# A change to a kernel

A Trainium2 kernel in Tile. Each change is traced through the code before it is run; then its result is given, and at the end why.

## The inputs

From the reference program:

~~~python
D_MODEL = 1024
BATCH = 1
SEQ = 256
DEPTH = 2
D_MIX = D_MODEL
D_POOL = D_MIX // 2
D_HGRN = D_MIX - D_POOL
POOL_WINDOWS = (2, 4, 8, 16)
N_POOL_GROUPS = len(POOL_WINDOWS)
POOL_GROUP_DIM = D_POOL // N_POOL_GROUPS
HGRN_HEADS = 4
HGRN_HEAD_DIM = D_HGRN // HGRN_HEADS
CHUNK = 64
D_IN = D_POOL + 4 * D_HGRN
D_FF = ((8 * D_MODEL // 3 + 127) // 128) * 128
ALPHA = (2.0 * DEPTH) ** 0.25
BETA = (8.0 * DEPTH) ** -0.25
LN_EPS = 1e-5
RMS_EPS = 1e-6
kernel_name = "macaron_pool_hgrn2_deepnorm_hybrid"
_drawn_inputs = setup_inputs
def setup_inputs(seed: int = 0) -> dict:
    key = jax.random.key(seed)
    ks = jax.random.split(key, 16)
    nrm = jax.random.normal
    f32 = jnp.float32
    x = nrm(ks[0], (BATCH, SEQ, D_MODEL), f32)
    w_in = nrm(ks[1], (DEPTH, D_MODEL, D_IN), f32) * D_MODEL ** -0.5
    pool_w = nrm(ks[2], (DEPTH, N_POOL_GROUPS, POOL_GROUP_DIM, POOL_GROUP_DIM), f32) * POOL_GROUP_DIM ** -0.5
    pool_scale = 1.0 + 0.02 * nrm(ks[3], (DEPTH, D_POOL), f32)
    lb_param = 0.5 * nrm(ks[4], (DEPTH, D_HGRN), f32)
    hgrn_norm_g = 1.0 + 0.02 * nrm(ks[5], (DEPTH, HGRN_HEAD_DIM), f32)
    w_out = nrm(ks[6], (DEPTH, D_MIX, D_MODEL), f32) * (D_MIX ** -0.5 * BETA)
    ffn1_gate = nrm(ks[7], (DEPTH, D_MODEL, D_FF), f32) * D_MODEL ** -0.5
    ffn1_up = nrm(ks[8], (DEPTH, D_MODEL, D_FF), f32) * D_MODEL ** -0.5
    ffn1_down = nrm(ks[9], (DEPTH, D_FF, D_MODEL), f32) * (D_FF ** -0.5 * BETA)
    ffn2_gate = nrm(ks[10], (DEPTH, D_MODEL, D_FF), f32) * D_MODEL ** -0.5
    ffn2_up = nrm(ks[11], (DEPTH, D_MODEL, D_FF), f32) * D_MODEL ** -0.5
    ffn2_down = nrm(ks[12], (DEPTH, D_FF, D_MODEL), f32) * (D_FF ** -0.5 * BETA)
    ln_g = 1.0 + 0.02 * nrm(ks[13], (DEPTH, 3, D_MODEL), f32)
    ln_b = 0.02 * nrm(ks[14], (DEPTH, 3, D_MODEL), f32)
    return {"x": x, "w_in": w_in, "pool_w": pool_w, "pool_scale": pool_scale, "lb_param": lb_param,
            "hgrn_norm_g": hgrn_norm_g, "w_out": w_out, "ffn1_gate": ffn1_gate, "ffn1_up": ffn1_up,
            "ffn1_down": ffn1_down, "ffn2_gate": ffn2_gate, "ffn2_up": ffn2_up, "ffn2_down": ffn2_down,
            "ln_g": ln_g, "ln_b": ln_b}
def setup_inputs(seed=0):
    import zlib
    import numpy as np
    out = dict(_drawn_inputs(seed))
    spreads = {}
    factors = {'pool_scale': 8.0, 'hgrn_norm_g': 8.0}
    for name, (base, spread) in spreads.items():
        noise = np.random.default_rng([zlib.crc32(name.encode()), seed]).standard_normal(out[name].shape)
        drawn = base * np.exp(spread * noise) if base else spread * noise
        out[name] = __import__('jax').numpy.asarray(drawn.astype(out[name].dtype))
    for name, factor in factors.items():
        out[name] = (out[name] * factor).astype(out[name].dtype)
    return out
~~~

## The kernel

This version passes the check below.

~~~python
from contextlib import ExitStack
import numpy as np
import concourse.bass as bass
import concourse.tile as tile
from concourse import mybir
from concourse.masks import make_identity
from concourse._compat import with_exitstack
F32 = mybir.dt.float32
F32R = mybir.dt.float32r
U8 = mybir.dt.uint8
AF = mybir.ActivationFunctionType
ALU = mybir.AluOpType
PSUM = bass.MemoryType.PSUM
P = 128
D = 1024
S = 256
DEPTH = 2
KT = D // P
DFF = 2816
GW = 256
NG = DFF // GW
NB = 5
NH = 4
ET = 1024
ALPHA = (2.0 * DEPTH) ** 0.25
LN_EPS = 1e-5
RMS_EPS = 1e-6
S32, FAR, S128, M128, M32, S8, M8, ODD = 0, 128, 224, 320, 512, 704, 832, 1024
WINDOWS = (2, 4, 8, 16)
PAD = 16
WOUT_ORDER = (4, 5, 6, 7, 0, 1, 2, 3)
TINY = 2.0 ** -60
NEG = -1e30
RAW, NW, NX, ND = 5, 8, 2, 6
AHEAD, BEHIND = 100, 400
PINNED, STARTED = 4, 4
HT = 6
WARM = 14
class Later:
    def __init__(self):
        self.clock, self.count, self.queue = 0, 0, []
    def __call__(self, slots, fn):
        self.queue.append((self.clock + slots, self.count, fn))
        self.count += 1
    def run(self, until):
        while self.queue:
            item = min(self.queue, key=lambda q: q[:2])
            if item[0] > until:
                return
            self.queue.remove(item)
            item[2]()
    def tick(self):
        self.clock += 1
        self.run(self.clock)
    def wait(self, ready):
        while not ready():
            item = min(self.queue, key=lambda q: q[:2])
            self.queue.remove(item)
            item[2]()
@with_exitstack
def trunk(ctx: ExitStack, tc: tile.TileContext, t, out: bass.AP):
    nc = tc.nc
    pool = lambda name, bufs, **kw: ctx.enter_context(tc.tile_pool(name=name, bufs=bufs, **kw))
    cp = pool("const", 1)
    rawp = pool("raw", RAW)
    wp = pool("w", NW)
    xp = pool("x", 3)
    xtp = pool("xt", 1)
    sp = pool("small", 2)
    gbp = pool("gb", 1)
    psa = pool("psa", 4, space=PSUM)
    psg = pool("psg", 4, space=PSUM)
    ctx.enter_context(tc.manual_schedule(engines={mybir.EngineType.PE}))
    later = Later()
    def scoped(name):
        p = tc.tile_pool(name=name, bufs=1, side="right", reuse_waits="tile")
        return p, p.__enter__()
    def mm3(ps, lh, ll, wh, wl, start, stop):
        nc.tensor.matmul(ps, lh, wh, start=start, stop=False)
        nc.tensor.matmul(ps, lh, wl, start=False, stop=False)
        nc.tensor.matmul(ps, ll, wh, start=False, stop=stop)
        later.tick()
    def halves(dst_h, dst_l, src):
        first = nc.scalar.copy(dst_h, src)
        return first, nc.vector.tensor_tensor(dst_l, src, dst_h.bitcast(F32), ALU.subtract)
    pinned = [0]
    class Weight:
        def __init__(self, src, ring, bufs, cuts=1):
            self.src, self.ring, self.bufs, self.cuts = src, ring, bufs, cuts
            self.uses = 2
            self.parts = None
            stream.append(self)
        def load(self):
            p = wp if self.ring == "w" else scope[0]
            older = rings.setdefault(self.ring, []) if p else None
            if p is None or len(older) >= self.bufs and older[-self.bufs].uses:
                return False
            older.append(self)
            self.raw = rawp.tile([P, ET], F32, name="raw")
            wh = p.tile([P, ET], F32R, name=self.ring + "h", bufs=self.bufs)
            wl = p.tile([P, ET], F32R, name=self.ring + "l", bufs=self.bufs)
            self.parts = (wh, wl)
            if self.cuts == 1:
                self.fetch(0)
                first, second = self.split(0)
                if position[0] < STARTED + 6:
                    tc.keep_in_program_order(first)
                if pinned[0]:
                    tc.keep_in_program_order(second)
                pinned[0] = max(0, pinned[0] - 1)
            return True
        def cut(self, c):
            return slice(c * ET // self.cuts, (c + 1) * ET // self.cuts)
        def fetch(self, c):
            nc.sync.dma_start(self.raw[:, self.cut(c)], self.src[:, self.cut(c)])
        def split(self, c):
            cs = self.cut(c)
            return halves(self.parts[0][:, cs], self.parts[1][:, cs], self.raw[:, cs])
        def used(self):
            self.uses -= 1
            if not self.uses:
                advance()
    stream, rings, scope, position = [], {}, [None], [0]
    def advance():
        with tc.high_priority(offset=-BEHIND):
            while position[0] < len(stream) and stream[position[0]].load():
                position[0] += 1
    def open_ffn():
        guard, scope[0] = scoped("ffn")
        advance()
        return guard
    def close_ffn(guard):
        scope[0] = None
        for ring in ("x", "d"):
            rings.pop(ring, None)
        guard.__exit__(None, None, None)
    x, xT = [None, None], [None, None]
    xt2 = xtp.tile([P, KT, 2, 2, P], F32R, name="xt")
    xth, xtl = (xt2[:, :, n].rearrange("p k h t -> p h k t") for n in range(2))
    place = [0, 1]
    class Transposed:
        def __init__(self, hf, nat, slots=(), cuts=(0, 4, 8)):
            self.h, self.l = xth[:, place[hf]], xtl[:, place[hf]]
            self.nat, self.cuts, self.done = nat, list(cuts), 0
            for n in slots:
                later(n, self.part)
        def part(self):
            a, b = self.cuts[0], self.cuts[1]
            pt = psg.tile([P, 4 * P], F32, name="gu").rearrange("p (k t) -> p k t", k=4)
            for k in range(a, b):
                nc.tensor.transpose(pt[:, k - a, :], self.nat[:, k * P:(k + 1) * P], ident)
            halves(self.h[:, a:b, :], self.l[:, a:b, :], pt[:, 0:b - a, :])
            self.done = b
            self.cuts.pop(0)
    def project(hf, ps, ws):
        xt = xT[hf]
        for kt in range(KT):
            later.wait(lambda: xt.done > kt)
            wh, wl = ws[kt // 2].parts
            cs = slice((kt % 2) * 512, (kt % 2) * 512 + 512)
            mm3(ps, xt.h[:, kt, :], xt.l[:, kt, :], wh[:, cs], wl[:, cs], kt == 0, kt == KT - 1)
            if kt % 2:
                ws[kt // 2].used()
    nc.scalar.preload_act_table_set("silu_and_others")
    def load_x(hf):
        x[hf] = xp.tile([P, D], F32, name="x")
        late_dma(x[hf], t["x"][hf * P:(hf + 1) * P, :])
    ident = cp.tile([P, P], F32, name="ident")
    make_identity(nc, ident)
    neghalf = cp.tile([P, NH], F32, name="neghalf")
    nc.gpsimd.memset(neghalf, -0.5)
    cumM = cp.tile([P, 2, 1024], F32R, name="cumM")
    masks = cp.tile([P, 896], U8, name="masks")
    fix = cp.tile([P, 4, PAD], F32, name="fix")
    pscale = cp.tile([P, DEPTH, 4], F32, name="pscale")
    gn = cp.tile([P, DEPTH], F32, name="gn")
    la = cp.tile([P, 512], F32, name="la")
    lm = cp.tile([P, 512], F32, name="lm")
    def late_dma(dst, src):
        tc.keep_in_program_order(nc.sync.dma_start(dst, src))
    def load_consts():
        for j in range(2):
            cm = rawp.tile([P, 1024], F32, name="raw")
            late_dma(cm, t["cumM"][:, j, :])
            nc.scalar.copy(cumM[:, j, :], cm)
        st = rawp.tile([P, 896], F32, name="raw")
        late_dma(st, t["masks"])
        nc.vector.tensor_copy(masks, st)
        late_dma(fix, t["fix"].to_broadcast([P, 4, PAD]))
        late_dma(pscale, t["pscale"])
        late_dma(gn, t["gn"])
    def load_gb(l, i):
        g = gbp.tile([P, D], F32, name="lng")
        b = gbp.tile([P, D], F32, name="lnb")
        late_dma(g, t["ln_g"][l, i:i + 1, :].to_broadcast([P, D]))
        late_dma(b, t["ln_b"][l, i:i + 1, :].to_broadcast([P, D]))
        return g, b
    def layer_norm(hf, accs, scale, gb, slots, last=False):
        z = xp.tile([P, D], F32, name="x")
        st = sp.tile([P, 2, 6], F32, name="st")
        mv = sp.tile([P, 2], F32, name="mv")
        rs = sp.tile([P, 1], F32, name="rs")
        for c in range(2):
            cs = slice(c * 512, c * 512 + 512)
            nc.vector.scalar_tensor_tensor(z[:, cs], accs[c], scale, x[hf][:, cs], ALU.mult, ALU.add)
            nc.vector.bn_stats(st[:, c, :], z[:, cs])
        nc.vector.bn_aggr(mv, st.rearrange("p a b -> p (a b)"))
        nc.vector.tensor_scalar_add(rs, mv[:, 1:2], LN_EPS / ALPHA ** 2)
        nc.gpsimd.tensor_tensor(rs, rs, neghalf[:, 0:1], ALU.pow)
        for c in range(2):
            cs = slice(c * 512, c * 512 + 512)
            nc.vector.scalar_tensor_tensor(z[:, cs], z[:, cs], mv[:, 0:1], gb[0][:, cs], ALU.subtract, ALU.mult)
            nc.vector.scalar_tensor_tensor(z[:, cs], z[:, cs], rs, gb[1][:, cs], ALU.mult, ALU.add)
            if last:
                nc.sync.dma_start(out[hf * P:(hf + 1) * P, cs], z[:, cs])
        x[hf] = z
        pinned[0] = PINNED
        if not last:
            xT[hf] = Transposed(hf, z, slots)
    class FFN:
        def __init__(self, l, w, ln_i, first=False, last=False):
            gu, dn = t["gu"][l, w], t["dn"][l, w]
            self.first, self.last, self.mixer_next = first, last, not w
            self.slots = ((16, 18), (16, 18) if w else (13, 14))
            self.accs = [None, None]
            self.gw, self.dw, self.ht = {}, {}, {}
            self.ln = (l, ln_i)
            self.gb = None
            for g in range(NG):
                self.gw[g] = []
                for kq in range(4):
                    extra = (4 * g + kq) % (NW + NX) >= NW
                    self.gw[g].append(Weight(gu[g, kq], *(("x", NX) if extra else ("w", NW)),
                                             2 if first and g == 0 else 1))
                for n in {0: [], 1: [0, 1], 2: [], NG - 1: [NG - 2, NG - 1]}.get(g, [g - 1]):
                    self.dw[n] = [Weight(dn[2 * n + i], "d", ND) for i in range(2)]
        def G(self, g, n):
            if self.turned(g):
                ps = [psg.tile([P, 2 * S], F32, name="gu") for _ in range(2)]
                for part in range(2):
                    for kt in range(KT):
                        later.wait(lambda: min(xT[0].done, xT[1].done) > kt)
                        self.columns(kt, n, part, ps[part], self.gw[g])
                        if kt % 2 and part:
                            self.gw[g][kt // 2].used()
                self.gate_turned(g, n, ps)
                return
            hf = n
            ps = psg.tile([P, 2 * GW], F32, name="gu")
            project(hf, ps, self.gw[g])
            self.gate(g, hf, ps)
        def turned(self, g):
            return 1 < g < NG - 1
        def columns(self, kt, i, part, ps, ws):
            wh, wl = ws[kt // 2].parts
            c = (kt % 2) * 512 + part * GW + i * P
            x = xt2[:, kt].rearrange("p l h t -> p (l h t)")
            nc.tensor.matmul(ps, wh[:, c:c + P], x, start=kt == 0, stop=False)
            nc.tensor.matmul(ps[:, S:2 * S], wl[:, c:c + P], x[:, 0:S], start=False, stop=kt == KT - 1)
            if kt % 2:
                later.tick()
        def gate_turned(self, g, i, ps):
            gate = scope[0].tile([P, S], F32, name="sil", bufs=2)
            h = scope[0].tile([P, S], F32, name="hn", bufs=2)
            hth = scope[0].tile([P, 2, P], F32R, name="hth", bufs=HT)
            htl = scope[0].tile([P, 2, P], F32R, name="htl", bufs=HT)
            with tc.high_priority(offset=AHEAD):
                for dst, p in zip((gate, h), ps):
                    nc.scalar.copy(dst, p[:, S:2 * S])
                    nc.vector.tensor_tensor(dst, p[:, 0:S], dst, ALU.add)
                nc.scalar.activation(gate, gate, AF.Silu)
                nc.vector.tensor_tensor(h, h, gate, ALU.mult)
                halves(hth.rearrange("p h t -> p (h t)"), htl.rearrange("p h t -> p (h t)"), h)
            self.ht[g, i] = (hth, htl)
        def gate(self, g, hf, ps):
            sil = scope[0].tile([P, GW], F32, name="sil", bufs=2)
            hn = scope[0].tile([P, GW], F32, name="hn", bufs=2)
            with tc.high_priority(offset=AHEAD):
                nc.scalar.activation(sil, ps[:, 0:GW], AF.Silu)
                nc.vector.tensor_tensor(hn, sil, ps[:, GW:2 * GW], ALU.mult)
            later(4 if (g, hf) in ((0, 0), (NG - 1, 1)) else 6, lambda: self.T(g, hf, hn))
        def start(self):
            ws = self.gw[0]
            for w in ws:
                w.load()
            position[0] = STARTED
            pinned[0] = 6
            cuts = (0, 1, 2, 4, 6, 8)
            xr = [xp.tile([P, KT // 2, S], F32, name="x") for _ in range(2)]
            arrived = lambda a, b: xr[a // 4][:, a % 4:a % 4 + b - a, :]
            for a, b in zip(cuts, cuts[1:]):
                nc.sync.dma_start(arrived(a, b), t["xT"][:, a:b, :])
                for k in range(a, b):
                    ws[k // 2].fetch(k % 2)
            for hf in range(2):
                xT[hf] = Transposed(hf, None, cuts=cuts)
            ps = [psa.tile([P, 2 * GW], F32, name="acc") for _ in range(2)]
            def split_x(n):
                a, b = cuts[n], cuts[n + 1]
                for hf in range(2):
                    halves(xT[hf].h[:, a:b, :], xT[hf].l[:, a:b, :], arrived(a, b)[:, :, hf * P:(hf + 1) * P])
                    xT[hf].done = b
            def multiply(kt):
                self.pair(kt, ws, ps)
            zero = scope[0].tile([P, 256], mybir.dt.bfloat16, name="zero")
            nc.vector.memset(zero, 0.0)
            idle = psg.tile([P, 512], F32, name="gu")[:, 0:256]
            for _ in range(WARM):
                nc.tensor.matmul(idle, zero[:, 0:P], zero, start=True, stop=True)
            with tc.manual_schedule(engines={mybir.EngineType.Activation, mybir.EngineType.DVE}):
                for what in "X0 W0 M0 X1 W1 M1 X2 W2 M2 W3 M3 X3 W4 M4 W5 M5 X4 W6 M6 W7 M7".split():
                    {"X": split_x, "W": lambda k: ws[k // 2].split(k % 2), "M": multiply}[what[0]](int(what[1]))
            for w in ws:
                w.uses = 0
            advance()
            for hf in range(2):
                self.gate(0, hf, ps[hf])
            ps = [psg.tile([P, 2 * GW], F32, name="gu") for _ in range(2)]
            for kt in range(KT):
                self.pair(kt, self.gw[1], ps)
                if kt % 2:
                    self.gw[1][kt // 2].uses = 0
                    advance()
            for hf in range(2):
                self.gate(1, hf, ps[hf])
        def pair(self, kt, ws, ps):
            wh, wl = ws[kt // 2].parts
            cs = slice((kt % 2) * 512, (kt % 2) * 512 + 512)
            for hf in range(2):
                xt = xT[hf]
                mm3(ps[hf], xt.h[:, kt, :], xt.l[:, kt, :], wh[:, cs], wl[:, cs], kt == 0, kt == KT - 1)
        def T(self, g, hf, hn):
            pt = psg.tile([P, 4 * P], F32, name="gu")[:, 0:2 * P].rearrange("p (k t) -> p k t", k=2)
            for i in range(2):
                nc.tensor.transpose(pt[:, i, :], hn[:, i * P:(i + 1) * P], ident)
            hth = scope[0].tile([P, 2, P], F32R, name="hth", bufs=HT)
            htl = scope[0].tile([P, 2, P], F32R, name="htl", bufs=HT)
            with tc.high_priority(offset=AHEAD):
                halves(hth, htl, pt)
            self.ht[g, hf] = (hth, htl)
        def D(self, g, hf):
            if self.turned(g):
                ht = [[p[:, place[hf], :] for p in self.ht[g, i]] for i in range(2)]
            else:
                later.wait(lambda: (g, hf) in self.ht)
                ht = [[p[:, i, :] for p in self.ht[g, hf]] for i in range(2)]
            if g == 0:
                self.accs[hf] = [psa.tile([P, 512], F32, name="acc") for _ in range(2)]
            if g == 4 and hf == 0:
                self.gb = load_gb(*self.ln)
                if self.first:
                    load_consts()
                    for n in range(2):
                        load_x(n)
            dw = [w.parts for w in self.dw[g]]
            for c in range(2):
                cs = slice(c * 512, c * 512 + 512)
                for i in range(2):
                    mm3(self.accs[hf][c], ht[i][0], ht[i][1], dw[i][0][:, cs], dw[i][1][:, cs],
                        g == 0 and i == 0, g == NG - 1 and i == 1)
            for w in self.dw[g]:
                w.used()
            if g == NG - 1:
                layer_norm(hf, self.accs[hf], 0.5 / ALPHA, self.gb, self.slots[hf], self.last)
        def run(self):
            G, D = self.G, self.D
            if self.first:
                self.start()
                D(0, 0)
                D(0, 1)
                G(2, 0)
                D(1, 0)
                D(1, 1)
                G(2, 1)
            else:
                G(0, 0)
                G(1, 0)
                D(0, 0)
                G(0, 1)
                D(1, 0)
                G(1, 1)
                D(0, 1)
                G(2, 0)
                D(1, 1)
                G(2, 1)
            for g in range(3, NG - 1):
                G(g, 0)
                D(g - 1, 0)
                G(g, 1)
                if g < NG - 2:
                    D(g - 1, 1)
            G(NG - 1, 0)
            D(NG - 2, 0)
            D(NG - 1, 0)
            G(NG - 1, 1)
            if self.mixer_next:
                tc.keep_in_program_order(nc.scalar.preload_act_table_set("natural_log_exp_and_others"))
            if self.first:
                with tc.high_priority(offset=-BEHIND):
                    lower_bounds()
            for g in range(NG - 3, NG):
                D(g, 1)
    def lower_bounds():
        pr = rawp.tile([P, 2, 512], F32, name="raw")
        for i in range(2):
            late_dma(pr[:, i, :], t["lb"][i:i + 1, :].to_broadcast([P, 512]))
        p0, p1 = pr[:, 0, :], pr[:, 1, :]
        m, r = la, lm
        nc.vector.tensor_tensor(m, p0, p1, ALU.max)
        for p in (p0, p1):
            nc.vector.tensor_tensor(p, p, m, ALU.subtract)
            tc.keep_in_program_order(nc.scalar.activation(p, p, AF.Exp))
        nc.vector.tensor_tensor(m, p0, p1, ALU.add)
        for c in range(4):
            cs = slice(c * P, (c + 1) * P)
            nc.vector.reciprocal(r[:, cs], m[:, cs])
        for p in (p0, p1):
            nc.vector.tensor_tensor(p, p, r, ALU.mult)
        nc.vector.tensor_tensor(p1, p0, p1, ALU.add)
        nc.vector.tensor_tensor(p1, p1, p0, ALU.subtract)
        nc.vector.tensor_scalar(p0, p1, -1.0, 1.0, ALU.mult, ALU.add)
        for dst, v in ((m, p1), (r, p0)):
            nc.vector.tensor_scalar_max(dst, v, TINY)
            nc.scalar.activation(dst, dst, AF.Ln)
            nc.vector.tensor_scalar(v, v, 0.0, NEG, ALU.is_le, ALU.mult)
            nc.vector.tensor_tensor(dst, dst, v, ALU.add)
    def log_sigmoid(dst, src, tmp):
        nc.scalar.activation(tmp, src, AF.Abs)
        nc.scalar.activation(tmp, tmp, AF.Exp, scale=-1.0)
        nc.scalar.activation(tmp, tmp, AF.Ln, bias=1.0)
        nc.vector.scalar_tensor_tensor(dst, src, 0.0, tmp, ALU.min, ALU.subtract)
    class Mixer:
        def __init__(self, l):
            self.l = l
            self.win = [[Weight(t["win"][l, b, kq], "w", NW) for kq in range(4)] for b in range(NB)]
            self.wout = {kt: Weight(t["wout"][l, kt], "w", NW) for kt in WOUT_ORDER}
        def run(self):
            return mixer(self.l, self.win, self.wout)
    def mixer(l, win, wout):
        guard, mp = scoped("mix")
        def block(b, hf):
            ps = psg.tile([P, 512], F32, name="gu")
            project(hf, ps, win[b])
            return ps
        ps_f0 = block(0, 0)
        pw = mp.tile([P, 4, P], F32, name="pw")
        late_dma(pw, t["pw"][l])
        lf, kn, qn, v, sg, u, mt = ([None, None] for _ in range(7))
        kT, qT, A256, Pm, P01 = [None, None], [None, None], [None, None], [None, None], [None]
        def mixed(hf):
            if hf:
                mt[hf] = xth[:, place[0]], xtl[:, place[0]]
            else:
                mt[hf] = [xtp.tile([P, KT, P], F32R, name=n) for n in ("mth", "mtl")]
            return mt[hf]
        def post_f(hf, ps):
            f = mp.tile([P, 512], F32, name="tA", bufs=2)
            nc.scalar.copy(f, ps)
            tmp = mp.tile([P, 512], F32, name="tB", bufs=2)
            ls = mp.tile([P, 512], F32, name="tC", bufs=2)
            log_sigmoid(ls, f, tmp)
            if l > 0:
                nc.vector.tensor_tensor(ls, ls, lm, ALU.add)
            kn[hf] = mp.tile([P, 512], F32, name="kn")
            nc.vector.tensor_tensor(f, ls, f, ALU.subtract)
            nc.scalar.activation(kn[hf], f, AF.Exp)
            if l > 0:
                nc.vector.tensor_tensor(tmp, ls, la, ALU.subtract)
                nc.vector.tensor_tensor(ls, ls, la, ALU.max)
                nc.scalar.activation(tmp, tmp, AF.Abs)
                nc.scalar.activation(tmp, tmp, AF.Exp, scale=-1.0)
                nc.scalar.activation(tmp, tmp, AF.Ln, bias=1.0)
                nc.vector.tensor_tensor(ls, ls, tmp, ALU.add)
            lh = mp.tile([P, 512], F32R, name="lh", bufs=2)
            ll = mp.tile([P, 512], F32R, name="ll", bufs=2)
            halves(lh, ll, ls)
            lf[hf] = (lh, ll)
            def go():
                kT[hf] = flip(kn[hf], "kT")
            later(13, go)
        def flip(nat, name):
            pt = psg.tile([P, NH * P], F32, name="gu").rearrange("p (k t) -> p k t", k=NH)
            for h in range(NH):
                nc.tensor.transpose(pt[:, h, :], nat[:, h * P:(h + 1) * P], ident)
            o = mp.tile([P, NH, P], F32, name=name, bufs=2)
            nc.scalar.copy(o, pt)
            return o
        def post_q(hf, ps):
            A256[hf] = mp.tile([P, NH, P], F32, name=f"A{hf}")
            q = mp.tile([P, 512], F32, name="tA", bufs=2)
            nc.scalar.activation(q, ps, AF.Copy, scale=float(P) ** -0.5)
            def go():
                qT[hf] = flip(q, "qT")
                later(5, lambda: diagonal(hf, q))
                lag = 7 + 4 * l
                for h in range(NH):
                    later(lag + 2 * h, lambda h=h: decays(hf, h))
                later(lag + 9, lambda: grams(hf, 0))
                later(lag + 14, lambda: grams(hf, 1))
                if hf == 1:
                    later(lag + 17, cross)
            later(4, go)
        def diagonal(hf, q):
            prod = mp.tile([P, NH, P], F32, name="tB", bufs=2)
            dg = sp.tile([P, NH], F32, name="dg")
            flat = prod.rearrange("p h d -> p (h d)")
            nc.vector.tensor_tensor(flat, q, kn[hf], ALU.mult)
            nc.vector.tensor_reduce(dg, prod, mybir.AxisListType.X, ALU.add)
            Pm[hf] = mp.tile([P, NH, P], F32, name="Pm", bufs=2)
            for h in range(NH):
                nc.vector.tensor_scalar_mul(Pm[hf][:, h, :], ident, dg[:, h:h + 1])
        Es = [[None, None], [None, None]]
        def blocked(a, n):
            return a.rearrange("p j (n b) -> p j n b", n=n)
        def spans():
            for off, B in ((M128, 128), (M32, 32), (M8, 8)):
                for q in range(3):
                    w, n = (3 - q) * B // 4, P // B
                    yield B, n, q, off, n * w, slice((q + 1) * B // 4, B)
                    off += n * w
        def decays(hf, h):
            lh, ll = lf[hf]
            hp, j = h // 2, h % 2
            if j == 0:
                Es[hf][hp] = mp.tile([P, 2, ODD + 64], F32, name="E", bufs=2)
            E = Es[hf][hp]
            hs = slice(h * P, (h + 1) * P)
            for c in range(2):
                pe = psa.tile([P, 512], F32, name="acc")
                cs = slice(c * 512, c * 512 + 512)
                nc.tensor.matmul(pe, lh[:, hs], cumM[:, hf, cs], start=True, stop=False)
                nc.tensor.matmul(pe, ll[:, hs], cumM[:, hf, cs], start=False, stop=True)
                nc.scalar.activation(E[:, j, cs], pe, AF.Exp)
            if j == 0:
                return
            pairs = slice(2 * hp, 2 * hp + 2)
            k, q, far = kT[hf][:, pairs, :], qT[hf][:, pairs, :], A256[hf][:, pairs, :]
            nc.gpsimd.tensor_copy(E[:, :, ODD:], q[:, :, 1::2])
            mul = lambda dst, a, b: nc.vector.tensor_tensor(dst, a, b, ALU.mult)
            e = E[:, :, S128:M128]
            mul(e, e, k[:, :, 0:96])
            for _, n, _, off, size, ts in spans():
                e = blocked(E[:, :, off:off + size], n)
                mul(e, e, blocked(q, n)[:, :, :, ts])
            e32 = blocked(E[:, :, S32:FAR], 4)
            side = (k, q)[hf]
            mul(blocked(far, 4)[:, :, :, 24:32], e32[:, :, :, 24:32], blocked(side, 4)[:, :, :, 24:32])
            mul(blocked(far, 4)[:, :, :, 0:24], blocked(E[:, :, FAR:S128], 4), blocked(side, 4)[:, :, :, 0:24])
            mul(e32[:, :, :, 0:24], e32[:, :, :, 0:24], blocked(k, 4)[:, :, :, 0:24])
            e = E[:, :, S8:M8]
            mul(e, e, k)
        def grams(hf, hp):
            E = Es[hf][hp]
            scores = Pm[hf][:, 2 * hp:2 * hp + 2, :]
            ps = {B: psa.tile([P, 2, w], F32, name="acc") for B, w in ((128, 192), (32, 192), (8, 256))}
            for B, rows, s0, t0 in ((128, 96, S128, M128), (32, P, S32, M32), (8, P, S8, M8)):
                for j in range(2):
                    nc.tensor.matmul(ps[B][0:rows, j, :], E[:, j, s0:s0 + rows], E[:, j, t0:t0 + ps[B].shape[2]],
                                     start=True, stop=True)
            first = {128: M128, 32: M32, 8: M8}
            m = 0
            for B, n, q, off, size, ts in spans():
                src = ps[B][:, :, off - first[B]:off - first[B] + size]
                if B == 128:
                    rows = slice(32 * q, 32 * q + 32)
                    nc.scalar.copy(scores[rows, :, ts], src[rows])
                else:
                    mask = blocked(masks[:, m:m + 2 * size].rearrange("p (j c) -> p j c", j=2), n)
                    nc.vector.copy_predicated(blocked(scores, n)[:, :, :, ts], mask, blocked(src, n))
                    m += 2 * size
            mask = masks[:, m:m + 128].rearrange("p (j c) -> p j c", j=2)
            nc.vector.copy_predicated(scores[:, :, 1::2], mask, ps[8][:, :, 192:256])
        def cross():
            px = psa.tile([P, NH, P], F32, name="acc")
            for h in range(NH):
                nc.tensor.matmul(px[:, h, :], A256[0][:, h, :], A256[1][:, h, :], start=True, stop=True)
            P01[0] = mp.tile([P, NH, P], F32, name="P01")
            nc.scalar.copy(P01[0], px)
        def post_v(hf, ps):
            v[hf] = mp.tile([P, 512], F32, name="v", bufs=2)
            nc.scalar.copy(v[hf], ps)
        def post_g(hf, ps):
            sg[hf] = mp.tile([P, 512], F32, name="sg", bufs=2)
            nc.scalar.activation(sg[hf], ps, AF.Silu)
            later(5, lambda: output(hf))
        def output(hf):
            po = psa.tile([P, NH, P], F32, name="acc")
            for h in range(NH):
                hs = slice(h * P, (h + 1) * P)
                nc.tensor.matmul(po[:, h, :], Pm[hf][:, h, :], v[hf][:, hs], start=True, stop=hf == 0)
                if hf == 1:
                    nc.tensor.matmul(po[:, h, :], P01[0][:, h, :], v[0][:, hs], start=False, stop=True)
            sq = mp.tile([P, NH, P], F32, name="tB", bufs=2)
            nc.scalar.activation(sq, po, AF.Square)
            ms = sp.tile([P, NH], F32, name="ms")
            nc.vector.tensor_reduce(ms, sq, mybir.AxisListType.X, ALU.add)
            nc.vector.tensor_scalar(ms, ms, 1.0 / P, RMS_EPS, ALU.mult, ALU.add)
            nc.gpsimd.tensor_tensor(ms, ms, neghalf, ALU.pow)
            y = mp.tile([P, NH, P], F32, name="y", bufs=2)
            for h in range(NH):
                nc.vector.scalar_tensor_tensor(y[:, h, :], po[:, h, :], ms[:, h:h + 1],
                                               sg[hf][:, h * P:(h + 1) * P], ALU.mult, ALU.mult)
            def go():
                mixed(hf)
                pt = psg.tile([P, NH * P], F32, name="gu").rearrange("p (k t) -> p k t", k=NH)
                for h in range(NH):
                    nc.tensor.transpose(pt[:, h, :], y[:, h, :], ident)
                mh, ml = (m[:, 4:8, :] for m in mt[hf])
                nc.scalar.activation(mh, pt, AF.Copy, scale=gn[:, l:l + 1])
                nc.vector.scalar_tensor_tensor(ml, pt, gn[:, l:l + 1], mh.bitcast(F32), ALU.mult, ALU.subtract)
                ready[hf].add(1)
            later(8, go)
        ready = [set(), set()]
        sums = {}
        def post_u(hf, ps):
            un = mp.tile([P, 512], F32, name="u")
            nc.scalar.copy(un, ps)
            if hf == 0:
                for w in (1,) + WINDOWS[:-1]:
                    sums[w] = mp.tile([P, 4 if w < 4 else 6 - w.bit_length(), PAD + P], F32, name=f"sum{w}")
            def pooled():
                for w in sums:
                    if hf == 0:
                        nc.gpsimd.memset(sums[w][:, :, 0:PAD], 0.0)
                    else:
                        nc.gpsimd.tensor_copy(sums[w][:, :, 0:PAD], sums[w][:, :, P:P + PAD])
                pt = psg.tile([P, 4 * P], F32, name="gu").rearrange("p (k t) -> p k t", k=4)
                for g in range(4):
                    nc.tensor.transpose(pt[:, g, :], un[:, g * P:(g + 1) * P], ident)
                now = slice(PAD, PAD + P)
                nc.scalar.copy(sums[1][:, :, now], pt)
                pl = mp.tile([P, 4, P], F32, name="tB", bufs=2)
                for g, w in enumerate(WINDOWS):
                    half = sums[w // 2][:, -(4 - g):, :]
                    dst = sums[w][:, :, now] if w in sums else pl[:, g:g + 1, :]
                    nc.vector.tensor_tensor(dst, half[:, :, now], half[:, :, PAD - w // 2:PAD + P - w // 2], ALU.add)
                    mean = dst[:, 0, :]
                    if hf == 0:
                        nc.vector.tensor_tensor(mean[:, 0:PAD], mean[:, 0:PAD], fix[:, g, :], ALU.mult)
                    nc.vector.scalar_tensor_tensor(pl[:, g, :], mean, 1.0 / w, sums[1][:, g, now], ALU.mult, ALU.subtract)
                later(9, lambda: mapped(pl))
            def mapped(pl):
                py = psg.tile([P, 4 * P], F32, name="gu").rearrange("p (k t) -> p k t", k=4)
                for g in range(4):
                    nc.tensor.matmul(py[:, g, :], pw[:, g, :], pl[:, g, :], start=True, stop=True)
                for g in range(4):
                    mh, ml = (m[:, g, :] for m in mt[hf])
                    sc = pscale[:, l, g:g + 1]
                    nc.scalar.activation(mh, py[:, g, :], AF.Copy, scale=sc)
                    nc.vector.scalar_tensor_tensor(ml, py[:, g, :], sc, mh.bitcast(F32), ALU.mult, ALU.subtract)
                ready[hf].add(0)
            later(5, pooled)
        post_f(0, ps_f0)
        post_q(0, block(1, 0))
        post_f(1, block(0, 1))
        post_q(1, block(1, 1))
        for b, post in ((2, post_v), (3, post_g), (4, post_u)):
            for hf in range(2):
                ps = block(b, hf)
                if (b, hf) == (3, 0):
                    tc.keep_in_program_order(nc.scalar.preload_act_table_set("silu_and_others"))
                post(hf, ps)
        gb = load_gb(l, 1)
        for hf in range(2):
            if hf == 1:
                later.wait(lambda: all(len(r) == 2 for r in ready))
                guard.__exit__(None, None, None)
                guard = open_ffn()
            accs = [psa.tile([P, 512], F32, name="acc") for _ in range(2)]
            for n, kt in enumerate(WOUT_ORDER):
                later.wait(lambda: kt // 4 in ready[hf])
                wh, wl = wout[kt].parts
                for c in range(2):
                    cs = slice(c * 512, c * 512 + 512)
                    mm3(accs[c], mt[hf][0][:, kt, :], mt[hf][1][:, kt, :], wh[:, cs], wl[:, cs],
                        n == 0, n == KT - 1)
                wout[kt].used()
            if hf == 0:
                place.reverse()
            layer_norm(hf, accs, 1.0 / ALPHA, gb, (15, 17) if hf else (13, 15))
        return guard
    phases = []
    for l in range(DEPTH):
        phases += [FFN(l, 0, 0, first=l == 0), Mixer(l), FFN(l, 1, 2, last=l == DEPTH - 1)]
    guard, scope[0] = scoped("ffn")
    for n, phase in enumerate(phases):
        if isinstance(phase, Mixer):
            close_ffn(guard)
            guard = phase.run()
        else:
            phase.run()
    close_ffn(guard)
def _constants():
    i = np.arange(P)
    s, tt = i[:, None], i[None, :]
    side = lambda q: (s > tt) & (s < (tt // q + 1) * q)
    parts, masks = {}, []
    for B in (128, 32, 8):
        q, parts[B] = B // 4, []
        for a in range(3):
            cols = i[i % B >= (a + 1) * q][None, :]
            ref = cols // B * B + (a + 1) * q
            parts[B].append((s >= ref) & (s <= cols))
            if B < 128:
                masks += 2 * [(s // B == cols // B) & (s % B // q == a)]
    masks += 2 * [s + 1 == i[None, 1::2]]
    cum = np.zeros((P, 2, 1024), np.float32)
    for hf, far in enumerate((s > tt, s <= tt)):
        last = i % 32 >= 24
        cum[:, hf] = np.concatenate([np.where(last, far, side(8)), far[:, ~last], side(32)[:, 0:96]]
                                    + parts[128] + parts[32] + [side(2)] + parts[8], axis=1)
    masks = np.concatenate(masks, axis=1).astype(np.float32)
    w = np.array(WINDOWS, np.float32)[None, :, None]
    count = np.minimum(np.arange(1, PAD + 1, dtype=np.float32), w)
    return cum, masks, w / count
def _layout(inputs):
    a = {k: np.asarray(v) for k, v in inputs.items()}
    def gu(gate, up):
        both = np.stack([gate, up], axis=2).reshape(DEPTH, KT // 2, 2, P, 2, NG, GW)
        return both.transpose(0, 5, 1, 3, 2, 4, 6).reshape(DEPTH, NG, KT // 2, P, ET)
    w_in = a["w_in"].reshape(DEPTH, KT // 2, 2, P, NB, 512)[:, :, :, :, [2, 1, 3, 4, 0]]
    cum, masks, fix = _constants()
    return {
        "x": a["x"].reshape(S, D),
        "xT": a["x"].reshape(S, KT, P).transpose(2, 1, 0),
        "gu": np.stack([gu(a["ffn1_gate"], a["ffn1_up"]), gu(a["ffn2_gate"], a["ffn2_up"])], axis=1),
        "dn": np.stack([a["ffn1_down"], a["ffn2_down"]], axis=1).reshape(DEPTH, 2, DFF // P, P, D),
        "win": w_in.transpose(0, 4, 1, 3, 2, 5).reshape(DEPTH, NB, KT // 2, P, ET),
        "wout": a["w_out"].reshape(DEPTH, KT, P, D),
        "pw": a["pool_w"].transpose(0, 2, 1, 3),
        "pscale": a["pool_scale"].reshape(DEPTH, 4, P).transpose(2, 0, 1),
        "lb": a["lb_param"],
        "gn": a["hgrn_norm_g"].T,
        "ln_g": a["ln_g"],
        "ln_b": a["ln_b"],
        "cumM": cum,
        "masks": masks,
        "fix": fix,
    }
def kernel(**inputs):
    import concourse.bacc as bacc
    from concourse.bass_utils import run_bass_kernel_spmd
    nc = bacc.Bacc("TRN2", target_bir_lowering=False, num_devices=1, dynamic_dma_scratch_size=1024)
    arrays, aps = {}, {}
    for name, v in _layout(inputs).items():
        v = np.ascontiguousarray(v)
        arrays[f"in_{name}"] = v
        aps[name] = nc.dram_tensor(f"in_{name}", v.shape, mybir.dt.from_np(v.dtype), kind="ExternalInput").ap()
    out = nc.dram_tensor("out_0", (S, D), F32, kind="ExternalOutput").ap()
    with tile.TileContext(nc) as tc:
        trunk(tc, aps, out)
    r = run_bass_kernel_spmd(nc, [arrays], core_ids=[0])
    return np.asarray(r.results[0]["out_0"]).reshape(1, S, D)
~~~

## The check

Each version is built for the chip and then run in the instruction-level simulator with its race detector on. The run must end, and the outputs must be finite and agree with the reference within bounds. A version can fail by a data race, a semaphore race, a deadlock, NaN or inf, wrong values, a read of memory that it has not written, or a refusal by the build. The simulator fills memory that was never written with NaN and refuses most reads of bytes that still belong to an earlier tile. Tile gives a tile its slot at its first write; tiles of one tag take their slots in the order in which the code first writes them, while other ready work may be reordered; a deadlock over slots is found when the kernel is built. The race detector takes semaphore waits and drains, with what follows from them, as order. Queue order serves between TensorE's matmuls and transposes, except in the row-tile case below; on another engine it does not order a compute instruction's write after an earlier compute instruction's read, whatever the distance. It also counts as data races, when nothing orders them, two engines on one PSUM bank and 32-partition quadrant, reads included; two matmuls from different row tiles of one tiling mode into one bank and quadrant; and two Pool instructions in which different Q7 cores both read or both write the same 16 partitions, the cores being counted from each operand's start partition. A wait on an engine's compute instruction covers its earlier compute instructions. Most reads of SBUF or PSUM bytes last written under another tensor's name are refused, padding included.

## Change 1, to the kernel above

~~~diff
--- before.py
+++ after.py
@@ -234,31 +234,38 @@
                                              2 if first and g == 0 else 1))
                 for n in {0: [], 1: [0, 1], 2: [], NG - 1: [NG - 2, NG - 1]}.get(g, [g - 1]):
                     self.dw[n] = [Weight(dn[2 * n + i], "d", ND) for i in range(2)]
-        def G(self, g, n):
-            if self.turned(g):
-                ps = [psg.tile([P, 2 * S], F32, name="gu") for _ in range(2)]
-                for part in range(2):
-                    for kt in range(KT):
-                        later.wait(lambda: min(xT[0].done, xT[1].done) > kt)
-                        self.columns(kt, n, part, ps[part], self.gw[g])
-                        if kt % 2 and part:
-                            self.gw[g][kt // 2].used()
-                self.gate_turned(g, n, ps)
-                return
-            hf = n
+        def G(self, g, hf):
             ps = psg.tile([P, 2 * GW], F32, name="gu")
             project(hf, ps, self.gw[g])
             self.gate(g, hf, ps)
+        def GT(self, g):
+            later.wait(lambda: self.turned(g - 1) or all((g - 1, hf) in self.ht for hf in range(2)))
+            ps = [[psg.tile([P, 2 * S], F32, name="gu") for _ in range(2)] for _ in range(2)]
+            n = 0
+            for lo in range(2):
+                w = S if lo else 2 * S
+                blocks = [[0], [1]] if lo else [[0, 1]]
+                for block in blocks:
+                    for kt in range(KT):
+                        later.wait(lambda: min(xT[0].done, xT[1].done) > kt)
+                        weight = self.gw[g][kt // 2]
+                        for i in block:
+                            for part in range(2):
+                                c = (kt % 2) * 512 + part * GW + i * P
+                                x = xt2[:, kt].rearrange("p l h t -> p (l h t)")
+                                nc.tensor.matmul(ps[i][part][:, 2 * S - w:], weight.parts[lo][:, c:c + P], x[:, 0:w],
+                                                 start=kt == 0 and not lo, stop=kt == KT - 1 and lo == 1)
+                                n += w
+                                if n >= 3 * 512:
+                                    n -= 3 * 512
+                                    later.tick()
+                        if kt % 2 and block == [1]:
+                            weight.uses = 1
+                            weight.used()
+                    if lo:
+                        self.gate_turned(g, block[0], ps[block[0]])
         def turned(self, g):
             return 1 < g < NG - 1
-        def columns(self, kt, i, part, ps, ws):
-            wh, wl = ws[kt // 2].parts
-            c = (kt % 2) * 512 + part * GW + i * P
-            x = xt2[:, kt].rearrange("p l h t -> p (l h t)")
-            nc.tensor.matmul(ps, wh[:, c:c + P], x, start=kt == 0, stop=False)
-            nc.tensor.matmul(ps[:, S:2 * S], wl[:, c:c + P], x[:, 0:S], start=False, stop=kt == KT - 1)
-            if kt % 2:
-                later.tick()
         def gate_turned(self, g, i, ps):
             gate = scope[0].tile([P, S], F32, name="sil", bufs=2)
             h = scope[0].tile([P, S], F32, name="hn", bufs=2)
@@ -363,15 +370,14 @@
             if g == NG - 1:
                 layer_norm(hf, self.accs[hf], 0.5 / ALPHA, self.gb, self.slots[hf], self.last)
         def run(self):
-            G, D = self.G, self.D
+            G, GT, D = self.G, self.GT, self.D
             if self.first:
                 self.start()
                 D(0, 0)
                 D(0, 1)
-                G(2, 0)
+                GT(2)
                 D(1, 0)
                 D(1, 1)
-                G(2, 1)
             else:
                 G(0, 0)
                 G(1, 0)
@@ -380,13 +386,11 @@
                 D(1, 0)
                 G(1, 1)
                 D(0, 1)
-                G(2, 0)
+                GT(2)
                 D(1, 1)
-                G(2, 1)
             for g in range(3, NG - 1):
-                G(g, 0)
+                GT(g)
                 D(g - 1, 0)
-                G(g, 1)
                 if g < NG - 2:
                     D(g - 1, 1)
             G(NG - 1, 0)
~~~

### Trace

1. Hunks.
 - `G` loses its turned branch and serves only g = 0, 1, 10.
 - `GT(g)` is new. It takes four psg "gu" tiles, sweeps `parts[0]` over both column blocks, then `parts[1]` one block at a time, ticks by a column count, and releases each weight with `uses = 1; used()`.
 - `columns` goes.
 - `run` calls `GT(2)` where `G(2, 0)` stood, and `GT(g)` for g = 3..9 before `D(g - 1, 0)`. The tags concerned are gu, sil, hn, hth, htl, the w/x/d rings and raw.

2. Arithmetic. `xt2[:, kt]` is [P, l, h, t], flattened to 512 columns: 0:256 holds the high part of both halves, 256:512 the low part.
 - For lo = 0, w = 512, the output is `ps[i][part][:, 0:]` and the moving operand is `x[:, 0:512]`. So wh·xh lands in 0:256 and wh·xl in 256:512.
 - For lo = 1, w = 256, the output is columns 256: and the operand is `x[:, 0:256]`, which adds wl·xh.
 - `gate_turned` adds `p[:, 0:S]` and `p[:, S:2 * S]`, giving the same three products. The column c = (kt%2)*512 + part*256 + i*128 peaks at 512+256+128 = 896, ending at 1024. It equals the removed expression.

3. Flags. Each tile is 512 fp32, one bank, so four groups are open in four banks. The start flag comes at kt = 0, lo = 0 only and covers all 512 columns. Could one `start` clear another's bits? The Trainium skill page on PSUM limits the clearing to the output's own bank, and these are different tiles in different banks. The lo = 1 matmuls find their bits set by the lo = 0 writes and accumulate. Stop arrives at kt = 7, lo = 1 for each of the four, before the matching `gate_turned`.

4. Operands: stationary [128, 128] F32R, moving 512 or 256 F32R columns, output fp32 in PSUM of at most one bank. All legal. The local `x` in `GT` hides the outer list, but `GT` reads it only after assigning it, and the wait lambda uses `xT`.

5. PSUM slots. psg has 4 bufs and `GT` holds all 4. Could a deferred callback want a fifth while PE is in manual order? That would deadlock: its transpose would wait for a release that needs later PE matmuls. Callbacks using psg here are `T` and `Transposed.part`.
 - Ticks: n reaches 1536 after three matmuls, before the fourth tile's first write, so even the allocation order is exposed. The queue must be empty.
 - First FFN: `start` queues T(1,0) and T(1,1) six ticks ahead. D(0,0) and D(0,1) tick 4 each, so both run in D(0,1). The new wait at the top of `GT(2)` would run them anyway.
 - Other FFNs: `G(1, 1)` queues T(1,1) at +6, and D(0,1) gives 4 ticks. Two remain, which would fire inside `GT(2)`. The line `all((g - 1, hf) in self.ht for hf in range(2))` pops it first.
 - T(0,*) was demanded by D(0,*).
 - Transposed parts for half 1 (16, 18 or 15, 17) are demanded by `project` in `G(0, 1)`, before `GT(2)`. Half 0 is demanded by `G(0, 0)`.
 - Mixer callbacks: output and pooled are forced by `ready`, and any longer ones precede those. The two half projections and about 36 FFN ticks before `GT(2)` clear anything left.
 - g = 3..9: turned gates queue nothing, and D queues nothing before g = 10. The queue is empty, and the suspicion closes.

6. Back-to-back slots. `GT(g+1)` kt = 0 needs the four tiles of `GT(g)` released. Their readers are ACT copies and DVE adds, both traced inside `GT(g)`. These need sil/hn (2 bufs, earlier users ACT/DVE, or T transposes already in PE order) and hth/htl. No reader needs a later PE instruction. At g = 2 the hn tiles of gates (1,0) and (1,1) are read by T(1,*), forced ahead by the same wait.

7. hth/htl, HT = 6.
 - GT(3) needs the tiles of (0,*) freed. D(0,0) and D(0,1) come earlier.
 - GT(6) needs (3,*) freed: D(3,*) is done in the g = 4 trip.
 - Last trip, g = 9: writes (9,*) and needs (6,*) freed, done in trip 7.
 - Then (10,0) and (10,1) need (7,0) and (7,1): D(7,1) ran in trip 8. Live at the end are at most 8, 9 and (10,0), five tiles of the six.

8. Weights loaded when traced? Gate weight index 4g+kq needs index minus 10 released.
 - GT(2), indices 8..11: 8 and 9 use ring x (its first two, or, where one FFN follows another, behind 38 and 39 of that FFN, released in its GT(9)), while 10 and 11 need 0 and 1, released in `start` or G(0,1).
 - GT(3), 12..15 need 2..5: released by G(1,1) or `start`.
 - GT(9), 36..39 need 26..29, in g = 6 and 7, released.
 - The stream is in order, so dw blocks matter: gw[g] follows dw[g-2], which needs dw[g-5] finished; true. D(g-1,0) needs dw[g-1], which needs dw[g-4] finished; true. At g = 10, dw10 needs D(7,1), done.
 - No `parts` is None.

9. Release point. `weight.uses = 1; used()` fires at odd kt of block [1], lo = 1. Are all reads of that weight traced by then? lo = 0 is complete for all kt, block [0] of lo = 1 is complete, and block [1] has just issued both of its kt values. Yes. A replacement load therefore waits on no later PE instruction, and Tile supplies the semaphore. The release happens once per weight, four times per `GT`.

10. raw ring and constants. Loads of gw now trace inside `GT(5)`, before `load_consts` in D(4,0). Could the raw order close a cycle? Each weight's raw is freed by its halves, whose wh/wl slots wait on PE instructions earlier in program order, and those of `load_consts` by their copies; every edge points backwards. The edges of pinned and kept instructions also point backwards. No cycle forms from the printed lines.

11. Ticks: 8·4·512 + 2·8·2·256 = 24576, over 1536 = 16, equal to two old `G` calls. n ends at 0. No later slot count moves in total.

12. Engine conflicts. `gate_turned(g, 0)` reads ps[0] banks while PE writes ps[1] banks; different banks, so no collision. xt2 is rewritten by Transposed parts only after G(10,*), and mixer writes come later still. Tile orders the WAR. SBUF does not grow.

13. Weighing. Products, flags, slots, weight availability and release all hold. The riskiest access is the first write of the four "gu" tiles while T(1,1) is two ticks away; the wait at the top of `GT` closes it. The remaining risk is a scheduler cycle that the printed lines do not show. The forecast is a pass.

Verdict before the run: it passes the check (chance of passing: 90 in 100).

### Result

The version passed the check. It also gave the right result on a Trainium2 chip.

## Why change 1 passed

A near version deadlocked:

~~~text
DeadlockException: Deadlock detected!
Tile gu_3234 (needed by I-3235, InstMatmult from kernel.py::341) is waiting for a slot of tag 'gu' (without tag= or offset=, a tile's tag is its name) of pool 'psg' (bufs=4); all of that tag's slots are held by gu_3224, gu_3225, gu_3226, gu_3227.
Tile xh_3300 (needed by I-3303, InstTensorCopy from kernel.py::84) is waiting for a slot of tag 'xh' (without tag= or offset=, a tile's tag is its name) of pool 'ffn' (bufs=2); all of that tag's slots are held by xh_2947, xh_2953.
[cut]
~~~

From that version to this one:

~~~diff
--- before.py
+++ after.py
@@ -240,4 +240,5 @@
             self.gate(g, hf, ps)
         def GT(self, g):
+            later.wait(lambda: self.turned(g - 1) or all((g - 1, hf) in self.ht for hf in range(2)))
             ps = [[psg.tile([P, 2 * S], F32, name="gu") for _ in range(2)] for _ in range(2)]
             n = 0
~~~

The change is most easily broken by slot use. `GT` opens four "gu" tiles in a pool of four and frees none before the `lo` = 1 sweep. TensorE is in manual order, so a deferred `T`, which needs a fifth "gu" tile, must not fire between the fourth tile's first write and `gate_turned(g, 0)`.

In a non-first FFN, `gate(1, 1)` queues `T(1, 1)` six ticks ahead. `D(0, 1)` gives four, so two are left at `GT(2)`. The added `later.wait(...)` requires both `(1, hf)` keys in `self.ht`, which runs that `T` before the first tile is written.

The near version lacks only this line. Its message shows `gu_3234`, needed by a matmul-class instruction, waiting while `gu_3224` to `gu_3227` hold every slot. Two ticks cost six 512-column matmuls, and the six ids from 3228 to 3233 fit that, so `gu_3234` is likely the tile of `T(1, 1)`. The transpose stands before the matmuls that would complete the four tiles. The stuck `xh_3300` is likely a consequence, since its ring is freed by later `GT` matmuls.

The rule comes from the message and the code. Before the change, `G` held only two of the four tiles, which left room for `T`. The first FFN is safe without the wait: `D(0, 0)` and `D(0, 1)` give eight ticks.

The trace in hindsight. The forecast was right. Step 5 decided it: it found the two ticks left and the line that clears them.

Step 5 is false in "about 36 FFN ticks before `GT(2)`": four `G` calls of 8 and three `D` calls of 4 give 44. The conclusion stands.

Step 7 is false in "GT(3) needs the tiles of (0,*) freed" for non-first FFNs. The order there is `T(0, 0)`, `T(1, 0)`, `T(0, 1)`, `T(1, 1)`, so `GT(3)` needs (0,0) and (1,0). Both are consumed by then.

The counts in steps 8 and 11 recompute. Step 10's "every edge points backwards" rested partly on a guess about the scheduler; the successful build settles that no slot cycle arises, and the chip run gave the right result.

To carry over. When a merged loop on a manually ordered TensorE holds every slot of a PSUM tag, count the ticks left on each deferred callback that takes that tag, in every phase variant, and find the line that forces it to run first.
